# A change to a kernel

A Trainium2 kernel in Tile for eight cores. Each change is traced through the code before it is run; then its result is given, and at the end why.

## The inputs

From the reference program:

~~~python
D_MODEL = 1024
BATCH = 1
SEQ = 1024
DEPTH = 1
CTX_LEN = 256
GRID_W = 64
N_HEADS = 16
N_KV_HEADS = 4
HEAD_DIM = 64
Q_GROUP = N_HEADS // N_KV_HEADS
WINDOW = 128
BLOCK = 128
N_FOURIER_GROUPS = 4
FOURIER_GROUP_DIM = 128
FOURIER_WIDTH = N_FOURIER_GROUPS * FOURIER_GROUP_DIM
D_FF = 2816
ROPE_BASE = 10000.0
AXIS_ROT_DIM = HEAD_DIM // 2
N_MOD = 9
RMS_EPS = 1e-6
NEG_INF = -1e30
ATTN_Q_W = N_HEADS * HEAD_DIM
ATTN_KV_W = N_KV_HEADS * HEAD_DIM
Q_OFF = 0
K_OFF = Q_OFF + ATTN_Q_W
V_OFF = K_OFF + ATTN_KV_W
U_OFF = V_OFF + ATTN_KV_W
GA_OFF = U_OFF + FOURIER_WIDTH
GF_OFF = GA_OFF + D_MODEL
D_IN = GF_OFF + D_MODEL
kernel_name = "hybrid_dit_window_gqa_fnet_macaron"
_drawn_inputs = setup_float32
def setup_float32(seed: int = 0) -> dict:
    key = jax.random.key(0)
    ks = jax.random.split(key, 24)
    f32 = jnp.float32
    def dense(k, shape, fan_in, gain=1.0):
        return jax.random.normal(k, shape, f32) * (gain * fan_in ** -0.5)
    def gain_vec(k, shape):
        return 1.0 + 0.05 * jax.random.normal(k, shape, f32)
    return {
        "x": jax.random.normal(ks[0], (BATCH, SEQ, D_MODEL), f32),
        "c": jax.random.normal(ks[1], (BATCH, D_MODEL), f32),
        "ctx": jax.random.normal(ks[2], (BATCH, CTX_LEN, D_MODEL), f32),
        "c_ctx": jax.random.normal(ks[3], (D_MODEL,), f32),
        "w_ada": dense(ks[4], (DEPTH, D_MODEL, N_MOD * D_MODEL), D_MODEL, 0.5),
        "b_ada": 0.02 * jax.random.normal(ks[5], (DEPTH, N_MOD * D_MODEL), f32),
        "g_ffn1": gain_vec(ks[6], (DEPTH, D_MODEL)),
        "w_ffn1_in": dense(ks[7], (DEPTH, D_MODEL, 2 * D_FF), D_MODEL),
        "w_ffn1_out": dense(ks[8], (DEPTH, D_FF, D_MODEL), D_FF),
        "g_mix": gain_vec(ks[9], (DEPTH, D_MODEL)),
        "w_in": dense(ks[10], (DEPTH, D_MODEL, D_IN), D_MODEL),
        "attn_sink": 0.5 * jax.random.normal(ks[11], (DEPTH, N_HEADS), f32),
        "w_attn_branch": dense(ks[12], (DEPTH, ATTN_Q_W, D_MODEL), ATTN_Q_W),
        "w_fourier_branch": dense(ks[13], (DEPTH, FOURIER_WIDTH, D_MODEL), FOURIER_WIDTH),
        "w_out": dense(ks[14], (DEPTH, D_MODEL, D_MODEL), D_MODEL),
        "g_ffn2": gain_vec(ks[15], (DEPTH, D_MODEL)),
        "w_ffn2_in": dense(ks[16], (DEPTH, D_MODEL, 2 * D_FF), D_MODEL),
        "w_ffn2_out": dense(ks[17], (DEPTH, D_FF, D_MODEL), D_FF),
        "g_final": gain_vec(ks[18], (D_MODEL,)),
    }
def setup_float32(seed=0):
    import zlib
    import numpy as np
    out = dict(_drawn_inputs(seed))
    spreads = {}
    factors = {'ctx': 4.984,
     'b_ada': 3.753,
     'g_ffn1': 7.214,
     'g_mix': 8.0,
     'attn_sink': 8.0,
     'g_ffn2': 7.734}
    for name, (base, spread) in spreads.items():
        noise = np.random.default_rng([zlib.crc32(name.encode()), seed]).standard_normal(out[name].shape)
        drawn = base * np.exp(spread * noise) if base else spread * noise
        out[name] = __import__('jax').numpy.asarray(drawn.astype(out[name].dtype))
    for name, factor in factors.items():
        out[name] = (out[name] * factor).astype(out[name].dtype)
    return out
def setup_inputs():
    return {k: jnp.asarray(v).astype(jnp.bfloat16) for k, v in setup_float32(0).items()}
~~~

## The kernel

This version passes the check below.

~~~python
import numpy as np
import ml_dtypes
import concourse.bass as bass
import concourse.tile as tile
from concourse import mybir
from concourse.libnrt import PhysicalAddress, get_dma_mask_from_physical, logical_to_physical_core_id
F32 = mybir.dt.float32
BF = mybir.dt.bfloat16
ACT = mybir.ActivationFunctionType
ALU = mybir.AluOpType
AX = mybir.AxisListType
EIGHT = ("core_a", "core_b", "hbm")
FOUR = ("core_a", "core_b")
NK = 8
FF = 1408
NFT = 11
SEQ = 1024
LAT = 256
CTX = 64
TOK = LAT + CTX
EPS = 1e-6
LIMIT = 1500000
LNEXP = "natural_log_exp_and_others"
def _phys(arm, logical):
    return PhysicalAddress.from_phys(logical_to_physical_core_id(logical, arm.node_id_4 & 1, trn_type="TRN2"))
def _mask(arm, logical):
    return get_dma_mask_from_physical(arm.pa.phys, _phys(arm, logical).phys)
def _mask_of(arm, src, dst):
    return bin(get_dma_mask_from_physical(_phys(arm, src).phys, _phys(arm, dst).phys)).count("1")
def input_shard_spec():
    return {
        "x": (None, FOUR, None),
        "ctx": (None, FOUR, None),
        "c": (None, EIGHT),
        "c_ctx": (EIGHT,),
        "w_ada": (None, EIGHT, None),
        "w_ffn1_out": (None, "hbm", None),
        "w_ffn2_out": (None, "hbm", None),
        "w_attn_branch": (None, None, "hbm"),
        "w_fourier_branch": (None, None, "hbm"),
        "w_out": (None, "hbm", None),
        "attn_sink": (None, "hbm"),
    }
def _constants():
    b16 = ml_dtypes.bfloat16
    ident = np.eye(128, dtype=np.float32)
    rot = np.zeros((128, 128), np.float32)
    for i in range(64):
        rot[2 * i + 1, 2 * i] = -1.0
        rot[2 * i, 2 * i + 1] = 1.0
    n = np.arange(SEQ)
    inv = 10000.0 ** (-np.arange(0, 32, 2, dtype=np.float64) / 32)
    ang = np.concatenate([(n // 64)[:, None] * inv, (n % 64)[:, None] * inv], axis=1)
    ang = np.repeat(ang.T, 2, axis=0)
    ang = np.concatenate([ang, ang], axis=0)
    cs = np.stack([np.cos(ang), np.sin(ang)], axis=1).astype(np.float32)
    cs = cs.reshape(128, 2, 4, LAT).transpose(2, 0, 1, 3).reshape(4 * 128, 2 * LAT)
    cs = np.repeat(cs.reshape(4, 1, 128, 2 * LAT), 2, axis=1).reshape(8 * 128, 2 * LAT)
    d = np.arange(128)
    fd = 2 * np.pi * np.outer(d, d) / 128
    scale = 1.0 / np.sqrt(128.0 * SEQ)
    dftd = np.concatenate([np.cos(fd), -np.sin(fd)], axis=1) * scale
    fn = 2 * np.pi * (np.outer(n, n) % SEQ) / SEQ
    dn = np.stack([np.cos(fn), np.sin(fn)], axis=0).reshape(2, 8, 128, 4, LAT)
    dn = dn.transpose(3, 2, 1, 0, 4).reshape(4, 1, 128, 8 * 2 * LAT)
    dn = np.repeat(dn, 2, axis=1).reshape(8 * 128, 8 * 2 * LAT)
    q = np.arange(128)[:, None]
    k = np.arange(128)[None, :]
    okl = k >= q
    okr = k <= q
    madd = np.zeros((4, 2, 128, 2, 640), np.float32)
    for j in range(4):
        for b in range(2):
            l = okl if (j, b) != (0, 0) else np.zeros_like(okl)
            r = okr if (j, b) != (3, 1) else np.zeros_like(okr)
            madd[j, :, :, b, 0:128] = np.where(l, 0.0, -1e30)
            madd[j, :, :, b, 256:384] = np.where(r, 0.0, -1e30)
    return {
        "ident": ident.astype(b16),
        "rot": rot.astype(b16),
        "cs": cs,
        "dftd": dftd.astype(b16),
        "dn": dn.astype(b16),
        "madd": madd.reshape(8 * 128, 1280).astype(b16),
    }
def kernel(tc: tile.TileContext, ins: dict, outs: list) -> None:
    nc = tc.nc
    out = outs[0]
    PS = nc.SBUF_PARTITION_STRIDE_BYTES
    C = {k: nc.inline_tensor(v, name="cst_" + k) for k, v in _constants().items()}
    pid = nc.sync.partition_id()
    hpid = pid % 2
    vpid = nc.vector.partition_id()
    vh = vpid % 2
    vj = vpid // 2
    gpid = nc.gpsimd.partition_id()
    w1in, w2in, win = ins["w_ffn1_in"][0], ins["w_ffn2_in"][0], ins["w_in"][0]
    def kp(ap):
        return ap.rearrange("(k p) f -> p k f", p=128)
    with (
        tc.sbuf_pool(name="cst", bufs=1) as cp,
        tc.sbuf_pool(name="wts", bufs=1) as wp,
        tc.sbuf_pool(name="act", bufs=1) as ap_,
        tc.sbuf_pool(name="wrk", bufs=2) as wk,
        tc.psum_pool(name="psb", bufs=2) as pb,
        tc.psum_pool(name="pss", bufs=3) as pq,
        tc.psum_pool(name="pso", bufs=1) as pp_,
        tc.manual_schedule(engines={mybir.EngineType.PE, mybir.EngineType.SP, mybir.EngineType.Activation, mybir.EngineType.DVE}),
    ):
        n_uid = [0]
        def T(pool, shape, dt, name, **kw):
            n_uid[0] += 1
            return pool.tile(shape, dt, name=f"{name}_{n_uid[0]}", tag=kw.pop("tag", name), **kw)
        def sm():
            return T(pq, [128, 512], F32, "sm")
        def smb():
            return T(pq, [128, 512], BF, "smb", tag="sm")
        def big():
            return T(pb, [128, 2, 512], F32, "big")
        SEG = [(0, 128), (128, TOK)]
        r_m1 = T(cp, [128, 8 * 32], F32, "r_m1")
        r_m2 = T(cp, [128, 8 * 112], F32, "r_m2")
        r_y1 = [[T(ap_, [128, 4 * (b - a)], BF, f"r_y1_{a}_{c}") for c in range(2)] for a, b in SEG]
        r_kv = T(ap_, [128, 2560], BF, "r_kv")
        r_u = T(ap_, [128, 2048], BF, "r_u")
        r_f = T(ap_, [128, 512], BF, "r_f")
        r_a = [T(ap_, [128, 512], BF, f"r_a{b}") for b in range(2)]
        r_y2 = [[T(ap_, [128, 512], BF, f"r_y2_{b}_{c}") for c in range(2)] for b in range(2)]
        r_y3 = T(ap_, [128, 1024], BF, "r_y3")
        r_o = [None] + [T(ap_, [128, 1024], BF, f"r_o{r}") for r in range(1, 8)]
        shared = [r_m1, r_m2, *r_y1[0], *r_y1[1], r_kv, r_u, r_f, *r_a, *r_y2[0], *r_y2[1], r_y3, *r_o[1:]]
        xt = T(ap_, [128, 3, 1024], BF, "xt", tag="G1")
        nc.sync.dma_start(xt[:, 0:2, :], ins["x"][0].rearrange("(b p) d -> p b d", p=128))
        cond = T(cp, [128, 2], BF, "cond")
        nc.sync.dma_start(cond[:, 0:1], ins["c"][0].rearrange("(p o) -> p o", o=1))
        nc.sync.dma_start(cond[:, 1:2], ins["c_ctx"][:].rearrange("(p o) -> p o", o=1))
        ident = T(cp, [128, 128], BF, "ident")
        nc.scalar.dma_start(ident[:], C["ident"][:])
        nc.scalar.dma_start(xt[0:64, 2, :], ins["ctx"][0])
        wada_r = ins["w_ada"][0]
        wada = [T(wp, [128, 2304], BF, "wada", bufs=2) for _ in range(4)]
        nc.scalar.dma_start(wada[0][:], wada_r[:, 0:2304])
        rows = T(cp, [128, 128], BF, "rows")
        nc.gpsimd.dma_start(rows[0:72, :], ins["b_ada"][0].rearrange("(r e) -> r e", e=128))
        for i, g in enumerate(("g_ffn1", "g_mix", "g_ffn2")):
            nc.gpsimd.dma_start(rows[72 + 8 * i : 80 + 8 * i, :], ins[g][0].rearrange("(r e) -> r e", e=128))
        GRP = [2, 3, 3, 3]
        inflight, limit = [], [1 << 30]
        def load(dst, src):
            ins_ = nc.sync.dma_start(dst, src).ins
            size = 2 * int(np.prod(dst.shape))
            total = size
            for other, osize in reversed(inflight):
                total += osize
                if total > limit[0]:
                    tc.add_manual_dep(
                        ins_, other.name, mybir.DependencyInfo(mybir.DependencyClass.Sync, mybir.DependencyReason.DATA), reason="loads in flight"
                    )
                    break
            inflight.append((ins_, size))
        def guard(dst, src):
            nc.vector.tensor_copy(dst[0:1], src[0:1])
        def load_in(w, name, tiles, g0, g1):
            for i in range(g0, g1):
                nf, f0 = GRP[i], sum(GRP[:i])
                t = T(wp, [128, NK, 2, nf * 128], BF, f"{name}{i}", tag=f"wfi{i}")
                if i == 1 and name == "w1i":
                    for sd in range(2):
                        guard(t[:, 0, sd, 0:1], mod[:, 0, 0:1])
                for sd in range(2):
                    load(
                        t[:, :, sd, :], kp(w)[:, :, bass.ds(hpid * FF + (sd * 2 * FF + f0 * 128), nf * 128)]
                    )
                tiles.append(t)
        def load_out(w, name):
            v = w.rearrange("(f p) d -> p f d", p=128)
            ta = T(wp, [128, 6, 1024], BF, name + "a", tag="wfoa")
            load(ta[:], v[:, 0:6, :])
            tb = T(wp, [128, 5, 1024], BF, name + "b", tag="wfob")
            load(tb[:], v[:, 6:11, :])
            return [ta[:, f, :] if f < 6 else tb[:, f - 6, :] for f in range(NFT)]
        w1t = []
        load_in(w1in, "w1i", w1t, 0, 1)
        ones = T(cp, [128, 128], BF, "ones")
        nc.vector.memset(ones[:], 1.0)
        mean = T(cp, [128, 128], BF, "mean")
        nc.vector.memset(mean[:], 1.0 / 1024.0)
        epsc = T(cp, [128, 1], F32, "epsc")
        nc.vector.memset(epsc[:], EPS)
        nc.scalar.preload_act_table_set(LNEXP)
        with tc.collective(replica_groups=[list(range(8))], shared_outs=[t[:] for t in shared], sems=24) as cc:
            sem_i = [0]
            def nsem():
                sem_i[0] += 1
                return cc.sems[sem_i[0] - 1]
            POOL = [mybir.EngineType.Pool]
            def send_all(dst, src):
                s = nsem()
                inc = cc.remote_dma_broadcast_einops(
                    dst[:].rearrange("p (r e) -> p r e", r=8), src[:], remote_sem=s, repeat="R p e -> S p R e"
                )
                cc.wait_inc(s, inc, acquire=[dst[:]])
            def send_pair(moves):
                sems = [nsem() for _ in moves]
                for arm in tc.SwitchCoreId(POOL, n=128):
                    pa = arm.pa
                    peer = PhysicalAddress.from_phys(pa.phys ^ 1)
                    for (dst, src), s in zip(moves, sems):
                        cc.remote_dma(dst, src, remote_sem=s, pid=peer.pnc, routing_id=peer.rid, dma_engine_mask=0xFFFF)
                for (dst, src), s in zip(moves, sems):
                    cc.wait_inc(s, 16, acquire=[dst])
            def send_column(dst, src, n):
                s = nsem()
                for arm in tc.SwitchCoreId(POOL, n=256):
                    lg = arm.logical
                    me, first = lg % 8, lg - lg % 8
                    free = 0xFFFF
                    tr = []
                    order = sorted(range(me % 2, 8, 2), key=lambda r: bin(_mask(arm, first + r)).count("1"))
                    for r in order:
                        can = _mask(arm, first + r) & free
                        mine = [e for e in range(16) if can >> e & 1][:4]
                        m = sum(1 << e for e in mine)
                        free &= ~m
                        to = _phys(arm, first + r)
                        tr.append(
                            bass.RemoteDMATransfer(
                                dma_engine_mask=m, srcs=[src], alu_op=bass.HOSTGEN_ALU_COPY,
                                dsts=[bass.Dst(dst[:, (me // 2) * n : (me // 2) * n + n], rid=to.rid, pnc=to.pnc, write_sem=s.sem)],
                            )
                        )
                    cc.remote_dma_fused(tr)
                cc.wait_inc(s, 16, acquire=[dst])
            silf = T(cp, [128, 2], F32, "silf")
            nc.scalar.activation(silf[:], cond[:], ACT.Exp, scale=-1.0)
            silc = T(cp, [128, 4], BF, "silc")
            def silu_cond():
                nc.vector.tensor_scalar(silf[:], silf[:], 1.0, None, ALU.add)
                nc.vector.reciprocal(silf[:], silf[:])
                nc.vector.tensor_tensor(out=silf[:], in0=silf[:], in1=cond[:], op=ALU.mult)
                nc.vector.tensor_copy(silc[:, 0:2], silf[:])
                nc.vector.tensor_tensor(out=silc[:, 2:4], in0=silf[:], in1=silc[:, 0:2], op=ALU.subtract)
            vec = T(cp, [128, 96], F32, "vec")
            mod = T(cp, [128, 72, 2], F32, "mod")
            def ada_mm(mps, t0, a, b):
                for t in range(a, b):
                    w = wada[t // 18]
                    nc.tensor.matmul(mps[:, 4 * (t - t0) : 4 * (t - t0) + 4], w[:, (t % 18) * 128 : (t % 18) * 128 + 128], silc[:], start=True, stop=True)
            def ada_send(mps, t0, t1, recv, nm):
                n = 2 * (t1 - t0)
                ms = T(cp, [128, n], F32, nm)
                nc.vector.tensor_reduce(
                    out=ms[:].rearrange("p (t s) -> p t s", s=2), in_=mps[:, 0 : 2 * n].rearrange("p (t l s) -> p t s l", l=2, s=2), axis=AX.X, op=ALU.add
                )
                send_all(recv, ms)
            def ada_recv(t0, t1, recv):
                nc.vector.tensor_reduce(
                    out=mod[:, t0:t1, :].rearrange("p t s -> p (t s)"), in_=recv[:].rearrange("p (r e) -> p e r", r=8), axis=AX.X, op=ALU.add
                )
                nc.vector.tensor_tensor(
                    out=mod[:, t0:t1, :], in0=mod[:, t0:t1, :], in1=vec[:, t0:t1].unsqueeze(2).broadcast_to([128, t1 - t0, 2]), op=ALU.add
                )
            def gscale(idx, g, nm):
                gs = T(cp, [128, 8, 2], F32, nm)
                nc.vector.scalar_tensor_tensor(
                    out=gs[:], in0=mod[:, 8 * idx : 8 * idx + 8, :], scalar=1.0,
                    in1=vec[:, 72 + 8 * g : 80 + 8 * g].unsqueeze(2).broadcast_to([128, 8, 2]), op0=ALU.add, op1=ALU.mult,
                )
                return gs
            def gate(idx, nm):
                t = T(cp, [128, 8, 2], F32, nm)
                nc.vector.tensor_scalar(t[:], mod[:, 8 * idx : 8 * idx + 8, :], 0.5, None, ALU.mult)
                return t
            hT = T(ap_, [128, NK, TOK], BF, "hT")
            xT = T(ap_, [128, NK, TOK], F32, "xT")
            def rstd(o_, ms):
                nc.scalar.activation(o_, ms, ACT.Ln, bias=epsc[:])
                nc.scalar.activation(o_, o_, ACT.Exp, scale=-0.5)
            def squares(st, xs, d, n):
                m = xs.shape[1]
                sq = T(wk, [128, 1280], BF, "sq")
                sv = sq[:, 0 : m * n].rearrange("p (e n) -> p e n", e=m)
                nc.scalar.activation(sv, xs, ACT.Square)
                for e in range(m):
                    nc.tensor.matmul(st[:, 0:n], mean[:], sv[:, e, :], start=d + e == 0, stop=d + e == NK - 1)
            def apply_norm(st, x, gs, sh, hout, a, b):
                n = b - a
                rs = T(wk, [128, TOK], F32, "rsb", bufs=1)
                rstd(rs[:, 0:n], st[:, 0:n])
                la, lb = min(a, LAT), min(b, LAT)
                for k in range(NK):
                    t = T(wk, [128, TOK], F32, "tn", bufs=4)
                    nc.vector.tensor_tensor(out=t[:, 0:n], in0=x[:, k, a:b], in1=rs[:, 0:n], op=ALU.mult)
                    if k % 3 == 1 and n < TOK:
                        nc.vector.tensor_scalar(hout[:, k, la:lb], t[:, 0 : lb - a], gs[:, k, 0:1], sh[:, k, 0:1], ALU.mult, ALU.add)
                    else:
                        nc.scalar.activation(hout[:, k, la:lb], t[:, 0 : lb - a], ACT.Identity, bias=sh[:, k, 0:1], scale=gs[:, k, 0:1])
                    if b > LAT:
                        nc.gpsimd.tensor_scalar(hout[:, k, LAT:b], t[:, LAT - a : n], gs[:, k, 1:2], sh[:, k, 1:2], ALU.mult, ALU.add)
            st = T(pp_, [128, 512], F32, "po")
            mps = None
            for k in range(NK):
                tr = smb()
                for b in range(3):
                    n = 128 if b < 2 else 64
                    nc.tensor.transpose(tr[:, b * 128 : b * 128 + n], xt[:n, b, k * 128 : k * 128 + 128], ident[:n, :n])
                nc.vector.tensor_copy(xT[:, k, :], tr[:, 0:TOK])
                if k == 1:
                    silu_cond()
                if k % 2:
                    squares(st, xT[:, k - 1 : k + 1, :], k - 1, TOK)
                if k == 5:
                    mps = T(pb, [128, 2, 512], F32, "big")
                    ada_mm(mps[:, 0, :], 0, 0, 16)
                    ada_send(mps[:, 0, :], 0, 16, r_m1, "ms1")
            vps = smb()
            nc.tensor.transpose(vps[:, 0:96], rows[0:96, :], ident[0:96, 0:96])
            nc.vector.tensor_copy(vec[:], vps[:, 0:96])
            ada_recv(0, 16, r_m1)
            gs1 = gscale(1, 0, "gs1")
            load_in(w1in, "w1i", w1t, 1, 3)
            load(wada[1][:], wada_r[:, 2304:4608])
            load_in(w1in, "w1i", w1t, 3, 4)
            apply_norm(st, xT, gs1, mod[:, 0:8, :], hT, 0, TOK)
            def gemm1(wt, h, a, b, put, between):
                n = b - a
                def mm(ps, gi, i, sd, k):
                    nc.tensor.matmul(ps[:, sd, 0:n], wt[gi][:, k, sd, i * 128 : i * 128 + 128], h[:, k, a:b], start=k == 0, stop=k == NK - 1)
                def post(ps, f):
                    sl = T(wk, [128, TOK], F32, "sl", tag="tn", bufs=4)
                    nc.scalar.activation(sl[:, 0:n], ps[:, 0, 0:n], ACT.Silu)
                    nc.vector.tensor_tensor(out=put(f), in0=sl[:, 0:n], in1=ps[:, 1, 0:n], op=ALU.mult)
                def psum(i):
                    return big() if i % 2 or n > 128 else sm()[:, 0:256].rearrange("p (s n) -> p s n", s=2)
                two = [big(), big()]
                for k in range(NK):
                    for i in range(2):
                        for sd in range(2):
                            mm(two[i], 0, i, sd, k)
                for i in range(2):
                    post(two[i], i)
                f = 2
                for gi in range(1, 4):
                    for i in range(GRP[gi]):
                        between(f)
                        ps = psum(f)
                        for sd in range(2):
                            for k in range(NK):
                                mm(ps, gi, i, sd, k)
                        post(ps, f)
                        f += 1
            a1 = T(ap_, [128, NFT, TOK], BF, "a1", tag="G2")
            mp2 = sm()
            late_mod = []
            def rest_of_ada(f):
                if f == 5:
                    ada_mm(mp2, 16, 16, 36)
                if f == 7:
                    ada_mm(mp2, 16, 36, 54)
                if f == 8:
                    ada_mm(mp2, 16, 54, 72)
                    ada_send(mp2, 16, 72, r_m2, "ms2")
                if f == 10:
                    ada_recv(16, 72, r_m2)
                    gt1, gs2, gt2 = gate(2, "gt1"), gscale(4, 1, "gs2"), gate(5, "gt2")
                    gs3, gt3 = gscale(7, 2, "gs3"), gate(8, "gt3")
                    late_mod.extend([gt1, gs2, gt2, gs3, gt3])
            load(wada[2][:], wada_r[:, 4608:6912])
            load(wada[3][:], wada_r[:, 6912:9216])
            limit[0] = LIMIT
            w1o = load_out(ins["w_ffn1_out"][0], "w1o")
            wm = [T(wp, [128, NK, n], BF, f"wm{i}", tag=f"wfi{i}") for i, n in enumerate((512, 768, 768))]
            pieces = [(0, 0, 1536, 256, 256), (0, 256, 1024, 128, 128), (0, 384, 1280, 128, 128)]
            pieces += [(1, 128 * t + 64 * g, 256 * g + 64 * t, 64, 512) for g in range(2) for t in range(4)]
            pieces += [(1, 512, 2048, 256, 512), (2, 0, 2304, 256, 512), (2, 256, 3072, 512, 512)]
            for i, dst, src, n, hs in pieces:
                if i == 1:
                    limit[0] = LIMIT // 2
                load(wm[i][:, :, dst : dst + n], kp(win)[:, :, bass.ds(hpid * hs + src, n)])
            def wcol(k, col, n=128):
                i = 0 if col < 512 else 1 if col < 1280 else 2
                o = col - (0, 512, 1280)[i]
                return wm[i][:, k, o : o + n]
            rot = T(cp, [128, 128], BF, "rot")
            load(rot[:], C["rot"][:])
            cs = T(cp, [128, 2, LAT], F32, "cs")
            load(cs[:], C["cs"][bass.ds(pid * 128, 128), :].rearrange("p (c n) -> p c n", c=2))
            dftd = T(cp, [128, 256], BF, "dftd")
            load(dftd[:], C["dftd"][:])
            madd = T(cp, [128, 2, 640], BF, "madd")
            load(madd[:], C["madd"][bass.ds(pid * 128, 128), :].rearrange("p (b n) -> p b n", b=2))
            sink = T(cp, [128, 8], BF, "sink")
            load(sink[:], ins["attn_sink"][0:1, :].broadcast_to([128, 8]))
            gfin = T(cp, [128, 1024], BF, "gfin")
            load(gfin[:], ins["g_final"][:].rearrange("(o d) -> o d", o=1).broadcast_to([128, 1024]))
            gemm1(w1t, hT, 0, TOK, lambda f: a1[:, f, :], rest_of_ada)
            gt1, gs2, gt2, gs3, gt3 = late_mod
            nc.scalar.preload_act_table_set(LNEXP)
            hM = T(ap_, [128, NK, TOK], BF, "hT")
            def norm_mix(si):
                a, b = SEG[si]
                st = T(pp_, [128, 512], F32, "po")
                for c in range(2):
                    xs = xT[:, 4 * c : 4 * c + 4, a:b]
                    nc.vector.tensor_tensor(out=xs, in0=xs, in1=r_y1[si][c][:].rearrange("p (e n) -> p e n", e=4), op=ALU.add)
                    squares(st, xs, 4 * c, b - a)
                    yield
                apply_norm(st, xT, gs2, mod[:, 24:32, :], hM, a, b)
                yield
            norms = [norm_mix(si) for si in range(2)]
            for si, (a, b) in enumerate(SEG):
                n = b - a
                s1 = [T(ap_, [128, 4, n], BF, f"s1_{si}_{c}") for c in range(2)]
                for c in range(2):
                    for e in range(4):
                        d = 4 * c + e
                        ps = sm()
                        for f in range(NFT):
                            nc.tensor.matmul(ps[:, 0:n], w1o[f][:, d * 128 : d * 128 + 128], a1[:, f, a:b], start=f == 0, stop=f == NFT - 1)
                        if e % 2 == 0:
                            sf = T(wk, [128, 512], F32, "sf", tag="yf")
                            sv = sf[:, 0 : 2 * n].rearrange("p (e n) -> p e n", e=2)
                        for lo, hi, i in [(a, min(b, LAT), 0)] + ([(LAT, b, 1)] if b > LAT else []):
                            nc.scalar.activation(sv[:, e % 2, lo - a : hi - a], ps[:, lo - a : hi - a], ACT.Copy, scale=gt1[:, d, i : i + 1])
                        if e % 2:
                            nc.vector.tensor_copy(s1[c][:, e - 1 : e + 1, :], sv)
                            nc.vector.tensor_tensor(out=xT[:, d - 1 : d + 1, a:b], in0=xT[:, d - 1 : d + 1, a:b], in1=sv, op=ALU.add)
                        if si == 1 and d in (2, 3, 5):
                            next(norms[0])
                    if si == 1 and c == 0:
                        send_pair([(r_y1[1][0][:], s1[0][:].rearrange("p e n -> p (e n)"))])
                if si == 0:
                    send_pair([(r_y1[0][c][:], s1[c][:].rearrange("p e n -> p (e n)")) for c in range(2)])
                else:
                    send_pair([(r_y1[1][1][:], s1[1][:].rearrange("p e n -> p (e n)"))])
            def proj(ps, col, a, b):
                for k in range(NK):
                    nc.tensor.matmul(ps, wcol(k, col), hM[:, k, a:b], start=k == 0, stop=k == NK - 1)
            def rope(ps, m, blk, outs):
                cb = [cs[:, i, 128 * blk : 128 * blk + 128].unsqueeze(1).broadcast_to([128, m, 128]) for i in range(2)]
                v = lambda ap: ap.rearrange("p (t n) -> p t n", n=128)
                raw = T(wk, [128, 512], BF, "raw", bufs=1)
                nc.scalar.copy(raw[:, 0 : 128 * m], ps)
                pr = sm()
                nc.tensor.matmul(pr[:, 0 : 128 * m], rot[:], raw[:, 0 : 128 * m], start=True, stop=True)
                t1 = T(wk, [128, 512], F32, "rt1", bufs=1)
                nc.vector.tensor_tensor(out=v(t1[:, 0 : 128 * m]), in0=v(ps), in1=cb[0], op=ALU.mult)
                t2 = T(wk, [128, 512], F32, "rt2", bufs=1)
                nc.vector.tensor_tensor(out=v(t2[:, 0 : 128 * m]), in0=v(pr[:, 0 : 128 * m]), in1=cb[1], op=ALU.mult)
                nc.vector.tensor_tensor(out=outs, in0=v(t1[:, 0 : 128 * m]), in1=v(t2[:, 0 : 128 * m]), op=ALU.add)
            s_kv = T(ap_, [128, 640], BF, "s_kv", tag="s1_1_0")
            s_u = T(ap_, [128, 2, LAT], BF, "s_u", tag="s1_1_1")
            kloc = T(ap_, [128, 512], BF, "kloc")
            vl = T(ap_, [128, 4, 2, 64], BF, "vl")
            vc = T(ap_, [128, 2, 2, 64], BF, "vc")
            qT = T(ap_, [128, 2, 4, 128], BF, "qT")
            def kv(blk):
                a = 128 * blk
                pv = sm()
                for k in range(NK):
                    nc.tensor.matmul(pv[:, 0:128], hM[:, k, a : a + 128], wcol(k, 384), start=k == 0, stop=k == NK - 1)
                nc.scalar.copy(s_kv[:, 2 * a + 128 : 2 * a + 256], pv[:, 0:128])
                nc.vector.tensor_copy(vl[:, 1 + blk, :, :].rearrange("p g d -> p (g d)"), s_kv[:, 2 * a + 128 : 2 * a + 256])
                pk = sm()
                proj(pk[:, 0 : 128 + CTX * blk], 256, a, a + 128 + CTX * blk)
                if blk:
                    nc.vector.tensor_copy(s_kv[:, 512:576], pk[:, 128:192])
                return pk
            def krope(pk, blk):
                a = 128 * blk
                rope(pk[:, 0:128], 1, blk, kloc[:, 128 + a : 256 + a].unsqueeze(1))
                nc.vector.tensor_copy(s_kv[:, 2 * a : 2 * a + 128], kloc[:, 128 + a : 256 + a])
            def uu(blk):
                a = 128 * blk
                pu = sm()
                for i in range(2):
                    proj(pu[:, 128 * i : 128 * i + 128], 128 * i, a, a + 128)
                nc.scalar.copy(s_u[:, :, a : a + 128], pu[:, 0:256].rearrange("p (e n) -> p e n", e=2))
            def qq(blk):
                pq_ = sm()
                for t in range(4):
                    proj(pq_[:, 128 * t : 128 * t + 128], 512 + 128 * t, 128 * blk, 128 * blk + 128)
                return pq_
            gts = [T(ap_, [128, 4, LAT], BF, f"gates{w}") for w in range(2)]
            def gate_mm(w, blk):
                ps = sm()
                for m in range(4):
                    proj(ps[:, 128 * m : 128 * m + 128], 1024 + 512 * w + 128 * m, 128 * blk, 128 * blk + 128)
                return ps
            pgs = {}
            def gate_part(w, m):
                if m == 0:
                    pgs[w] = sm()
                proj(pgs[w][:, 128 * m : 128 * m + 128], 1024 + 512 * w + 128 * m, 128, 256)
                if m == 3:
                    gate_act(pgs[w], w, 1)
            def gate_act(ps, w, blk):
                nc.scalar.activation(gts[w][:, :, 128 * blk : 128 * blk + 128], ps[:].rearrange("p (m n) -> p m n", m=4), ACT.Tanh, scale=0.5)
            pk = kv(0)
            uu(0)
            krope(pk, 0)
            pqa = qq(0)
            next(norms[1])
            next(norms[1])
            rope(pqa[:], 4, 0, qT[:, 0, :, :])
            next(norms[1])
            pg0 = gate_mm(0, 0)
            gate_act(pg0, 0, 0)
            pg0 = gate_mm(1, 0)
            gate_act(pg0, 1, 0)
            pk = kv(1)
            pc = sm()
            proj(pc[:, 0:CTX], 384, LAT, TOK)
            nc.scalar.copy(s_kv[:, 576:640], pc[:, 0:CTX])
            krope(pk, 1)
            send_column(r_kv[:], s_kv[:], 640)
            uu(1)
            send_column(r_u[:], s_u[:].rearrange("p e n -> p (e n)"), 512)
            pqb = qq(1)
            rope(pqb[:], 4, 1, qT[:, 1, :, :])
            kvs = r_kv[:].rearrange("p (j s) -> p j s", j=4)
            kctx = T(ap_, [128, 4, 64], BF, "kctx")
            vctx = T(ap_, [128, 4, 64], BF, "vctx")
            kcf = kctx[:].rearrange("p j n -> p (j n)")
            vcf = vctx[:].rearrange("p j n -> p (j n)")
            offl = 256 + ((vj + 3) % 4) * 640
            offr = ((vj + 1) % 4) * 640
            nc.vector.tensor_copy(kloc[:, 0:128], r_kv[:, bass.ds(offl, 128)])
            nc.vector.tensor_copy(kctx[:], kvs[:, :, 512:576])
            nc.vector.tensor_copy(kloc[:, 384:512], r_kv[:, bass.ds(offr, 128)])
            nc.vector.tensor_copy(vctx[:], kvs[:, :, 576:640])
            nc.vector.tensor_copy(vl[:, 0, :, :].rearrange("p g d -> p (g d)"), r_kv[:, bass.ds(offl + 128, 128)])
            nc.vector.tensor_copy(vl[:, 3, :, :].rearrange("p g d -> p (g d)"), r_kv[:, bass.ds(offr + 128, 128)])
            def vc_unit():
                for i in range(2):
                    tp = smb()
                    nc.tensor.transpose(tp[:, 0:128], vcf[:, 128 * i : 128 * i + 128], ident[:])
                    nc.vector.tensor_copy(vc[:, i, :, :].rearrange("p g d -> p (g d)"), tp[:, 0:128])
            nsk = T(cp, [128, 8], F32, "nsk")
            nc.vector.tensor_scalar(nsk[:], sink[:], -1.0, None, ALU.mult)
            mn = T(ap_, [128, 16], F32, "mn")
            zs = T(ap_, [128, 16], F32, "zs")
            es = T(ap_, [128, 16], F32, "es")
            aT = [T(ap_, [128, 4, 128], BF, f"aT{b}") for b in range(2)]
            heads = [(b, g, t) for b in range(2) for g in range(2) for t in range(4)]
            col = [8 * b + 2 * t + g for b, g, t in heads]
            jks, pm, pT, po = {}, {}, {}, {}
            def score(i):
                b, g, t = heads[i]
                lo, hi = 64 * g, 64 * g + 64
                ps = big()
                lw = qT[lo:hi, b, t, :]
                nc.tensor.matmul(ps[:, 0, 0:320], lw, kloc[lo:hi, 128 * b : 128 * b + 320], start=True, stop=True)
                nc.tensor.matmul(ps[:, 1, 0:64], lw, kloc[lo:hi, 128 * b + 320 : 128 * b + 384], start=True, stop=True)
                nc.tensor.matmul(ps[:, 1, 64:320], lw, kcf[lo:hi, :], start=True, stop=True)
                jk = T(wk, [128, 2, 320], F32, "jk", tag="sq")
                nc.vector.tensor_tensor_reduce(
                    out=jk[:], in0=ps[:, :, 0:320], in1=madd[:, b, :].rearrange("p (s n) -> p s n", s=2), scale=-0.125,
                    scalar=nsk[:, 4 * g + t : 4 * g + t + 1], op0=ALU.add, op1=ALU.min, accum_out=mn[:, col[i] : col[i] + 1],
                )
                jks[i] = jk
            def expo(i):
                jk = jks[i]
                pm[i] = T(wk, [128, 640], BF, "pm", bufs=3)
                nc.scalar.activation(
                    pm[i][:], jk[:].rearrange("p s n -> p (s n)"), ACT.Exp, bias=mn[:, col[i] : col[i] + 1], scale=-1.0, accum_out=zs[:, col[i] : col[i] + 1]
                )
            def flip(i):
                tp = T(pq, [128, 640], BF, "smt", tag="sm")
                for kb in range(5):
                    nc.tensor.transpose(tp[:, 128 * kb : 128 * kb + 128], pm[i][:, 128 * kb : 128 * kb + 128], ident[:])
                pT[i] = T(wk, [128, 640], BF, "pT", bufs=3)
                (nc.scalar.copy if i % 2 else nc.vector.tensor_copy)(pT[i][:], tp[:])
            def value(i):
                b, g, t = heads[i]
                if i % 8 == 0:
                    po[b] = T(pp_, [128, 512], F32, "po")
                for kb in range(5):
                    vv = vl[:, b + kb, g, :] if kb < 3 else vc[:, kb - 3, g, :]
                    o_ = 128 * t + 64 * g
                    nc.tensor.matmul(po[b][:, o_ : o_ + 64], pT[i][:, 128 * kb : 128 * kb + 128], vv, start=kb == 0, stop=kb == 4)
            osb = {}
            def finish(b):
                c8 = slice(8 * b, 8 * b + 8)
                sv = sink[:].rearrange("p (g t) -> p t g", g=2)
                nc.vector.tensor_tensor(out=es[:, c8].rearrange("p (t g) -> p t g", g=2), in0=mn[:, c8].rearrange("p (t g) -> p t g", g=2), in1=sv, op=ALU.add)
                nc.scalar.activation(es[:, c8], es[:, c8], ACT.Exp)
                nc.vector.tensor_tensor(out=zs[:, c8], in0=zs[:, c8], in1=es[:, c8], op=ALU.add)
                nc.vector.reciprocal(zs[:, c8], zs[:, c8])
                osb[b] = T(wk, [128, 512], BF, "osb", tag="raw", bufs=1)
                nc.vector.tensor_tensor(
                    out=osb[b][:].rearrange("p (c d) -> p c d", d=64), in0=po[b][:].rearrange("p (c d) -> p c d", d=64),
                    in1=zs[:, c8].unsqueeze(2).broadcast_to([128, 8, 64]), op=ALU.mult,
                )
            def turn(b):
                tp = smb()
                for t in range(4):
                    nc.tensor.transpose(tp[:, 128 * t : 128 * t + 128], osb[b][:, 128 * t : 128 * t + 128], ident[:])
                nc.scalar.copy(aT[b][:].rearrange("p t n -> p (t n)"), tp[:])
                send_pair([(r_a[b][:], aT[b][:].rearrange("p t n -> p (t n)"))])
            dn = T(wp, [128, 8, 2, LAT], BF, "dn", tag="wfoa")
            waf = T(wp, [128, 12, 512], BF, "waf", tag="wfi3")
            wat = waf[:, 0:8, :]
            wft = waf[:, 8:12, :]
            wot = T(wp, [128, 4, 1024], BF, "wot", tag="wfob")
            w2t, w2o = [], []
            def late_loads():
                load(dn[:], C["dn"][bass.ds(pid * 128, 128), :].rearrange("p (t c n) -> p t c n", t=8, c=2))
                wa_r = ins["w_attn_branch"][0]
                for o in range(2):
                    for g in range(2):
                        base = (hpid * 512 if o == 0 else (1 - hpid) * 512) + g * 256
                        load(
                            wat[64 * g : 64 * g + 64, 4 * o : 4 * o + 4, :],
                            wa_r[bass.ds(base, 256), :].rearrange("(t d) c -> d t c", d=64),
                        )
                wf_r = ins["w_fourier_branch"][0]
                for o in range(2):
                    base = hpid * 256 if o == 0 else (1 - hpid) * 256
                    load(wft[:, 2 * o : 2 * o + 2, :], wf_r[bass.ds(base, 256), :].rearrange("(t p) c -> p t c", p=128))
                load(wot[:], ins["w_out"][0].rearrange("(t p) c -> p t c", p=128))
                load_in(w2in, "w2i", w2t, 0, 4)
                w2o.extend(load_out(ins["w_ffn2_out"][0], "w2o"))
            us = r_u[:].rearrange("p (j e n) -> p j e n", j=4, e=2)
            z = T(ap_, [128, 8, 2, 256], BF, "z", tag="G1")
            fT = T(ap_, [128, 2, LAT], BF, "fT")
            def four_a(t):
                ps = sm()
                for e in range(2):
                    nc.tensor.matmul(ps[:, 256 * e : 256 * e + 256], us[:, t // 2, e, 128 * (t % 2) : 128 * (t % 2) + 128], dftd[:], start=True, stop=True)
                (nc.scalar.copy if t % 2 else nc.vector.tensor_copy)(z[:, t, :, :].rearrange("p e n -> p (e n)"), ps[:])
            pfb = {}
            def four_b(e, t0, t1):
                if t0 == 0:
                    pfb[e] = sm()
                for t in range(t0, t1):
                    for sd in range(2):
                        nc.tensor.matmul(pfb[e][:, 0:LAT], z[:, t, e, 128 * sd : 128 * sd + 128], dn[:, t, sd, :], start=t + sd == 0, stop=t + sd == 8)
                if t1 == 8:
                    nc.scalar.copy(fT[:, e, :], pfb[e][:, 0:LAT])
                    if e == 1:
                        send_pair([(r_f[:], fT[:].rearrange("p e n -> p (e n)"))])
            yT = T(ap_, [128, 4, LAT], BF, "yT")
            rfv = r_f[:].rearrange("p (e n) -> p e n", e=2)
            rav = [r[:].rearrange("p (t n) -> p t n", t=4) for r in r_a]
            accs = {}
            def merge_part(b, kind, first, last):
                bs = slice(128 * b, 128 * b + 128)
                ps = sm()
                for m in range(4):
                    for i in range(4):
                        if kind == 2:
                            w, rhs = wft, (fT[:, i, bs] if i < 2 else rfv[:, i - 2, bs])
                        else:
                            w, rhs = wat[:, 4 * kind : 4 * kind + 4, :], (rav[b] if kind else aT[b])[:, i, :]
                        nc.tensor.matmul(ps[:, 128 * m : 128 * m + 128], w[:, i, 128 * m : 128 * m + 128], rhs, start=i == 0, stop=i == 3)
                v = lambda ap: ap.rearrange("p (m n) -> p m n", m=4)
                if first:
                    accs[b] = T(wk, [128, 512], F32, "yf")
                    dst = accs[b]
                else:
                    dst = T(wk, [128, 512], F32, "rt1", bufs=1)
                nc.vector.scalar_tensor_tensor(out=v(dst[:]), in0=gts[kind == 2][:, :, bs], scalar=1.0, in1=v(ps[:]), op0=ALU.add, op1=ALU.mult)
                if not first:
                    nc.vector.tensor_tensor(out=yT[:, :, bs] if last else v(accs[b][:]), in0=v(dst[:]), in1=v(accs[b][:]), op=ALU.add)
            x2 = xT
            s2 = [[T(ap_, [128, 4, 128], BF, f"s2_{b}_{c}", tag=f"s1_0_{c}") for c in range(2)] for b in range(2)]
            def wo(b, c):
                bs = slice(128 * b, 128 * b + 128)
                ps = sm()
                for e in range(4):
                    d = 4 * c + e
                    for m in range(4):
                        nc.tensor.matmul(ps[:, 128 * e : 128 * e + 128], wot[:, m, 128 * d : 128 * d + 128], yT[:, m, bs], start=m == 0, stop=m == 3)
                for e in range(4):
                    d = 4 * c + e
                    pe = ps[:, 128 * e : 128 * e + 128]
                    nc.scalar.activation(s2[b][c][:, e, :], pe, ACT.Copy, scale=gt2[:, d, 0:1])
                xs = x2[:, 4 * c : 4 * c + 4, bs]
                nc.vector.tensor_tensor(out=xs, in0=xs, in1=s2[b][c][:], op=ALU.add)
                if c == 1:
                    send_pair([(r_y2[b][i][:], s2[b][i][:].rearrange("p e n -> p (e n)")) for i in range(2)])
            h2 = T(ap_, [128, NK, LAT], BF, "h2", tag="hT")
            def norm_ffn2(b):
                a = 128 * b
                st = sm()
                for c in range(2):
                    xs = x2[:, 4 * c : 4 * c + 4, a : a + 128]
                    nc.vector.tensor_tensor(out=xs, in0=xs, in1=r_y2[b][c][:].rearrange("p (e n) -> p e n", e=4), op=ALU.add)
                    squares(st, xs, 4 * c, 128)
                    yield
                apply_norm(st, x2, gs3, mod[:, 48:56, :], h2, a, a + 128)
                yield
            fill = [lambda: vc_unit()]
            fill += [lambda w=w, m=m: gate_part(w, m) for w in range(2) for m in range(4)]
            fill += [lambda t=t: four_a(t) for t in range(8)]
            fill += [lambda e=e, t=t: four_b(e, t, t + 2) for e in range(2) for t in range(0, 8, 2)]
            nfill = [0]
            def do_fill(n):
                while nfill[0] < min(n, len(fill)):
                    fill[nfill[0]]()
                    nfill[0] += 1
            norms2 = [norm_ffn2(b) for b in range(2)]
            for i in range(19):
                if 0 <= i - 2 < 16:
                    flip(i - 2)
                if i < 16:
                    score(i)
                if 0 <= i - 3 < 16:
                    value(i - 3)
                do_fill(int((i + 1) * 1.7))
                if i < 16:
                    expo(i)
                if i == 4:
                    guard(dn[:, 0, 0, 0:1], r_u[:, 0:1])
                    late_loads()
                if i == 10:
                    finish(0)
                if i == 11:
                    turn(0)
                if i == 14:
                    merge_part(0, 0, True, False)
                if i == 16:
                    merge_part(0, 1, False, False)
            finish(1)
            nc.scalar.preload_act_table_set(LNEXP)
            merge_part(0, 2, False, True)
            turn(1)
            merge_part(1, 2, True, False)
            wo(0, 0)
            wo(0, 1)
            merge_part(1, 0, False, False)
            next(norms2[0])
            next(norms2[0])
            merge_part(1, 1, False, True)
            next(norms2[0])
            nc.scalar.preload_act_table_set("silu_and_others")
            wo(1, 0)
            wo(1, 1)
            a2 = T(ap_, [128, NFT, LAT], BF, "a2", tag="G2")
            offs = [(1 - vh) * 128, vh * 128]
            gemm1(w2t, h2, 0, 128, lambda f: a2[:, f, bass.ds(offs[0], 128)], lambda f: next(norms2[1]) if f in (3, 4, 5) else None)
            x2b = T(ap_, [128, NK, 128], BF, "x2b", tag="yT")
            nc.vector.tensor_copy(x2b[:], x2[:, :, bass.ds(vh * 128, 128)])
            x2r = T(wp, [128, 1024], F32, "x2r", tag="wada", bufs=2)
            gbc = T(wp, [128, 1024], F32, "gbc", tag="wada", bufs=2)
            dg = T(ap_, [128, 8, 128], BF, "dg", tag="gates0")
            nc.vector.tensor_tensor(
                out=dg[:], in0=ident[:].unsqueeze(1).broadcast_to([128, 8, 128]), in1=gt3[:, :, 0:1].broadcast_to([128, 8, 128]), op=ALU.mult
            )
            def own_rows(f):
                if f not in (5, 7):
                    return
                i = f // 6
                tp = smb()
                for k in range(4):
                    nc.tensor.transpose(tp[:, 128 * k : 128 * k + 128], x2b[:, 4 * i + k, :], ident[:])
                nc.scalar.copy(x2r[:, 512 * i : 512 * i + 512], tp[:])
                pg = sm()
                nc.tensor.matmul(pg[:], ones[:], dg[:, 4 * i : 4 * i + 4, :].rearrange("p k n -> p (k n)"), start=True, stop=True)
                nc.scalar.copy(gbc[:, 512 * i : 512 * i + 512], pg[:])
            gemm1(w2t, h2, 128, 256, lambda f: a2[:, f, bass.ds(offs[1], 128)], own_rows)
            nc.scalar.preload_act_table_set(LNEXP)
            s3 = T(wk, [128, 1024], BF, "s3", tag="rt2", bufs=1)
            for i in range(2):
                sl = slice(512 * i, 512 * i + 512)
                ps = sm()
                for f in range(NFT):
                    nc.tensor.matmul(ps[:], a2[:, f, 0:128], w2o[f][:, sl], start=f == 0, stop=f == NFT - 1)
                nc.vector.tensor_tensor(out=s3[:, sl], in0=ps[:], in1=gbc[:, sl], op=ALU.mult)
            send_pair([(r_y3[:], s3[:])])
            nc.gpsimd.tensor_tensor(out=x2r[:], in0=x2r[:], in1=r_y3[:], op=ALU.add)
            x3 = gbc
            cuts = [(0, 512), (512, 768), (768, 1024)]
            s4 = T(ap_, [128, 3], F32, "s4")
            for i, (a, b) in enumerate(cuts):
                sl = slice(a, b)
                ps = sm()
                for f in range(NFT):
                    nc.tensor.matmul(ps[:, 0 : b - a], a2[:, f, 128:256], w2o[f][:, sl], start=f == 0, stop=f == NFT - 1)
                nc.vector.tensor_tensor(out=x3[:, sl], in0=ps[:, 0 : b - a], in1=gbc[:, sl], op=ALU.mult)
                nc.vector.tensor_tensor(out=x3[:, sl], in0=x3[:, sl], in1=x2r[:, sl], op=ALU.add)
                jq = T(wk, [128, 1280], BF, "sq")
                nc.scalar.activation(jq[:, 0 : b - a], x3[:, sl], ACT.Square, accum_out=s4[:, i : i + 1])
                nc.gpsimd.tensor_tensor(out=x3[:, sl], in0=x3[:, sl], in1=gfin[:, sl], op=ALU.mult)
            r4 = T(ap_, [128, 1], F32, "r4")
            nc.vector.tensor_reduce(out=r4[:], in_=s4[:], axis=AX.X, op=ALU.add)
            nc.scalar.activation(r4[:], r4[:], ACT.Ln, bias=epsc[:], scale=1.0 / 1024.0)
            nc.scalar.activation(r4[:], r4[:], ACT.Exp, scale=-0.5)
            o = T(ap_, [128, 1024], BF, "o", tag="qT")
            nc.vector.tensor_scalar(o[:, 0:512], x3[:, 0:512], r4[:], None, ALU.mult)
            nc.scalar.activation(o[:, 512:1024], x3[:, 512:1024], ACT.Copy, scale=r4[:])
            fin = [None] + [nsem() for _ in range(7)]
            for arm in tc.SwitchCoreId(POOL, n=256):
                lg = arm.logical
                me, first = lg % 8, lg - lg % 8
                to = _phys(arm, first)
                if me:
                    cc.remote_dma(r_o[me][:], o[:], remote_sem=fin[me], pid=to.pnc, routing_id=to.rid, dma_engine_mask=_mask(arm, first))
                else:
                    for r in range(1, 8):
                        cc.wait_inc(fin[r], _mask_of(arm, first + r, first), acquire=[r_o[r][:]])
        opid = nc.partition_id()
        with tc.If(opid == 0):
            for r in range(8):
                eng = nc.sync if r % 2 == 0 else nc.scalar
                eng.dma_start(out[0, 128 * r : 128 * r + 128, :], (r_o[r] if r else o)[:])
~~~

## The check

Each version is built for the chip and then run in the instruction-level simulator with its race detector on. The run must end, and the outputs must be finite and agree with the reference within bounds. A version can fail by a data race, a semaphore race, a deadlock, NaN or inf, wrong values, a read of memory that it has not written, or a refusal by the build. The simulator fills memory that was never written with NaN and refuses most reads of bytes that still belong to an earlier tile. Tile gives a tile its slot at its first write; tiles of one tag take their slots in the order in which the code first writes them, while other ready work may be reordered; a deadlock over slots is found when the kernel is built.

## Change 1, to the kernel above

~~~diff
--- before.py
+++ after.py
@@ -276,13 +276,17 @@
             def rstd(o_, ms):
                 nc.scalar.activation(o_, ms, ACT.Ln, bias=epsc[:])
                 nc.scalar.activation(o_, o_, ACT.Exp, scale=-0.5)
-            def squares(st, xs, d, n):
+            def square(xs, n):
                 m = xs.shape[1]
-                sq = T(wk, [128, 1280], BF, "sq")
+                sq = T(wk, [128, 1280], BF, "sq", bufs=3)
                 sv = sq[:, 0 : m * n].rearrange("p (e n) -> p e n", e=m)
                 nc.scalar.activation(sv, xs, ACT.Square)
-                for e in range(m):
+                return sv
+            def add_means(st, sv, d, n):
+                for e in range(sv.shape[1]):
                     nc.tensor.matmul(st[:, 0:n], mean[:], sv[:, e, :], start=d + e == 0, stop=d + e == NK - 1)
+            def squares(st, xs, d, n):
+                add_means(st, square(xs, n), d, n)
             def apply_norm(st, x, gs, sh, hout, a, b):
                 n = b - a
                 rs = T(wk, [128, TOK], F32, "rsb", bufs=1)
@@ -298,23 +302,25 @@
                     if b > LAT:
                         nc.gpsimd.tensor_scalar(hout[:, k, LAT:b], t[:, LAT - a : n], gs[:, k, 1:2], sh[:, k, 1:2], ALU.mult, ALU.add)
             st = T(pp_, [128, 512], F32, "po")
-            mps = None
-            for k in range(NK):
-                tr = smb()
-                for b in range(3):
-                    n = 128 if b < 2 else 64
-                    nc.tensor.transpose(tr[:, b * 128 : b * 128 + n], xt[:n, b, k * 128 : k * 128 + 128], ident[:n, :n])
-                nc.vector.tensor_copy(xT[:, k, :], tr[:, 0:TOK])
-                if k == 1:
+            trs = []
+            for k0, k1 in ((0, 3), (3, 6), (6, 8)):
+                tr = T(pq, [128, 3, TOK], BF, "trx", tag="sm")
+                for k in range(k0, k1):
+                    for b in range(3):
+                        n = 128 if b < 2 else 64
+                        nc.tensor.transpose(tr[:, k - k0, b * 128 : b * 128 + n], xt[:n, b, k * 128 : k * 128 + 128], ident[:n, :n])
+                trs.append((k0, k1, tr))
+            mps = T(pb, [128, 2, 512], F32, "big")
+            ada_mm(mps[:, 0, :], 0, 0, 16)
+            vps = T(pb, [128, 512], BF, "vps", tag="big")
+            nc.tensor.transpose(vps[:, 0:96], rows[0:96, :], ident[0:96, 0:96])
+            for k0, k1, tr in trs:
+                nc.vector.tensor_copy(xT[:, k0:k1, :], tr[:, 0 : k1 - k0, :])
+                add_means(st, square(xT[:, k0:k1, :], TOK), k0, TOK)
+                if k0 == 0:
                     silu_cond()
-                if k % 2:
-                    squares(st, xT[:, k - 1 : k + 1, :], k - 1, TOK)
-                if k == 5:
-                    mps = T(pb, [128, 2, 512], F32, "big")
-                    ada_mm(mps[:, 0, :], 0, 0, 16)
+                if k0 == 3:
                     ada_send(mps[:, 0, :], 0, 16, r_m1, "ms1")
-            vps = smb()
-            nc.tensor.transpose(vps[:, 0:96], rows[0:96, :], ident[0:96, 0:96])
             nc.vector.tensor_copy(vec[:], vps[:, 0:96])
             ada_recv(0, 16, r_m1)
             gs1 = gscale(1, 0, "gs1")
@@ -553,7 +559,7 @@
                 nc.tensor.matmul(ps[:, 0, 0:320], lw, kloc[lo:hi, 128 * b : 128 * b + 320], start=True, stop=True)
                 nc.tensor.matmul(ps[:, 1, 0:64], lw, kloc[lo:hi, 128 * b + 320 : 128 * b + 384], start=True, stop=True)
                 nc.tensor.matmul(ps[:, 1, 64:320], lw, kcf[lo:hi, :], start=True, stop=True)
-                jk = T(wk, [128, 2, 320], F32, "jk", tag="sq")
+                jk = T(wk, [128, 2, 320], F32, "jk", tag="sq", bufs=3)
                 nc.vector.tensor_tensor_reduce(
                     out=jk[:], in0=ps[:, :, 0:320], in1=madd[:, b, :].rearrange("p (s n) -> p s n", s=2), scale=-0.125,
                     scalar=nsk[:, 4 * g + t : 4 * g + t + 1], op0=ALU.add, op1=ALU.min, accum_out=mn[:, col[i] : col[i] + 1],
@@ -780,7 +786,7 @@
                     nc.tensor.matmul(ps[:, 0 : b - a], a2[:, f, 128:256], w2o[f][:, sl], start=f == 0, stop=f == NFT - 1)
                 nc.vector.tensor_tensor(out=x3[:, sl], in0=ps[:, 0 : b - a], in1=gbc[:, sl], op=ALU.mult)
                 nc.vector.tensor_tensor(out=x3[:, sl], in0=x3[:, sl], in1=x2r[:, sl], op=ALU.add)
-                jq = T(wk, [128, 1280], BF, "sq")
+                jq = T(wk, [128, 1280], BF, "sq", bufs=3)
                 nc.scalar.activation(jq[:, 0 : b - a], x3[:, sl], ACT.Square, accum_out=s4[:, i : i + 1])
                 nc.gpsimd.tensor_tensor(out=x3[:, sl], in0=x3[:, sl], in1=gfin[:, sl], op=ALU.mult)
             r4 = T(ap_, [128, 1], F32, "r4")
~~~

### Trace

1. The diff, in order.
 - `squares` is split into `square` (ScalarE Square into tag `sq`, now `bufs=3`, returning the view `sv`) and `add_means` (PE accumulation into `st`).
 - The first phase is rewritten. Eight `smb()` tiles become three `trx` tiles `[128, 3, TOK]` BF under tag `sm`. `mps` with `ada_mm` and the `vps` transpose move ahead of the evacuation loop. `vps` moves to tag `big`. The loop copies, squares and accumulates per group, with `silu_cond()` at `k0 == 0` and `ada_send` at `k0 == 3`.
 - `jk` in `score` gets `bufs=3` on tag `sq`.
 - `jq` in the last loop gets `bufs=3` on tag `sq`.

2. The split and its shapes. With groups (0,3), (3,6), (6,8), `m` is 3, 3, 2 and `n` is 320, so `m * n` is 960, 960, 640. All are at most 1280, the `sq` width. `add_means` takes `sv.shape[1]`, which is 3, 3, 2, so `d + e` runs 0..2, 3..5, 6..7. `start` is true only at 0 and `stop` only at 7. Each of the eight chunks enters the sum once, and `st` holds 320 fp32, which is 1280 bytes of one bank. In `norm_mix` the call `squares(st, xs, 4 * c, b - a)` still gives four chunks of 128 or 192. The arithmetic of the mean is unchanged.

3. The `trx` tiles. 3 × 320 × 2 = 1920 bytes, under the 2048 of a bank. Transpose outputs start at element 320(k−k0) + 128b, for example 0, 128, 256, 320, ..., 896, and 896 + 64 = 960 is the end. All starts are even and the run lengths are 128 or 64, so the 2-byte transposes fill whole aligned words, which is the condition the Trainium skill gives under PSUM for each element to land at its own address. Could a transpose clearing the bank's bits hurt a neighbour? Nothing accumulates in these banks at that time; `st` is in tag `po`.

4. Slots. Tag `sm` has `bufs=3`, and there are exactly three `trx` tiles; in the code, PE's writes of all three come before DVE's read of the first. No fourth `sm` tile is requested before those are read: the next `sm` user is `mp2 = sm()`, first written at `f == 5` of `gemm1`. Tag `big` has two slots of two banks: `mps` takes one and `vps` the other. `two = [big(), big()]` comes after the reads of both (`ada_send`'s reduce and the copy to `vec`). PSUM remains 4 + 3 + 1 = 8 banks. No cycle over slots appears here.

5. The partial read of the last group. `tr[:, 0 : k1 - k0, :]` with (6, 8) reads rows 0 and 1 only, 640 elements, all written by k = 6 and 7. For b = 2 the transpose input is `xt[:64, 2, ...]` and the output is 64 columns on 128 partitions. No unwritten column is read.

6. The moved `ada_mm(mps[:, 0, :], 0, 0, 16)`. Its matmul is `nc.tensor.matmul(mps[...], w[...], silc[:], start=True, stop=True)`, so it reads `wada[0]` and `silc`. `wada[0]` is loaded by `nc.scalar.dma_start(wada[0][:], ...)` well before. Who writes `silc`? Only `silu_cond`: `nc.vector.tensor_copy(silc[:, 0:2], silf[:])` and the subtract into `silc[:, 2:4]`. The definition emits nothing; the code writes when it is called.
 - Old order: `silu_cond()` at k = 1, `ada_mm` at k = 5, so the write came first.
 - New order: `ada_mm` is called after the transposes and before `for k0, k1, tr in trs`; the single `silu_cond()` call is inside that loop, at `k0 == 0`.
 So at the moment the sixteen matmuls are traced, `silc` has no writer at all.

7. Could the dependency tracking still order it correctly? Dependencies follow from the access history as instructions are traced. A read traced before a write gives the later write a write-after-read edge on the matmuls; it gives the matmuls no wait on the write. PE is also in `manual_schedule`, with the matmuls placed before any `add_means`. So the matmuls take `silc` as it is, and the two writes to `silc` in DVE's `silu_cond` are held until after them. No other line fills `silc`: `T(cp, [128, 4], BF, "silc")` only names the tile, and no memset touches it. The tile does not even have a slot at that read, as a slot comes with the first write. All sixteen matmuls, t = 0 to t = 15, read the same four unwritten columns.

8. Consequence. The bytes read are never-written memory, which the simulator holds as NaN; carried on, `ms1`, `r_m1`, `mod` and then `hT` would be NaN. The unwritten read is the earlier event on every schedule.

9. Remaining places. `vps` reads `rows[0:96, :]`, written by the four gpsimd loads (72 + 24 rows) before it, and `ident`, so that move is sound. `ada_send` at `k0 == 3` follows `ada_mm` in the trace. `silu_cond` reads `silf` and `cond`, both written earlier.

10. Space. Tag `sq` has a slot of 2560 bytes (`[128, 1280]` BF and `[128, 2, 320]` F32 alike), so a third slot adds 2560 bytes a partition. All three requests carry `bufs=3`, so the tag is consistent. This is small growth against about 208 KiB. The Exp reads in `expo` follow `score` as before.

11. Weighing. The shapes, banks, slots and accumulation flags close. The one fault is certain: `ada_mm` reads `silc` before the code's only write to it. The forecast is a read of a tile that was never written, met before any NaN could reach an output. A refusal by the builder for a tile with no slot would be the same read caught earlier.

Verdict before the run: it reads memory that it has not written, or goes out of bounds (chance of passing: 3 in 100).

### Result

The version read memory that it had not written, or went out of bounds.

~~~text
concourse.bass_interp.WorkerFailure: Worker process crashed during simulation: 1 (exit code 1), 2 (exit code 1), 3 (exit code 1), 4 (exit code 1), 5 (exit code 1), 6 (exit code 1), 7 (exit code 1), 8 (exit code 1)
Worker 1 raised RuntimeError: Attempt to read data for sbuf tensor silc_37_179 (id: 42) accessed memory that's uninitialized
(The other workers' errors are in this exception's `raised`, and on stderr.)
~~~

## Why change 1 failed

Another version passed the same check. Against the failing version:

~~~diff
--- before.py
+++ after.py
@@ -310,17 +310,20 @@
                         n = 128 if b < 2 else 64
                         nc.tensor.transpose(tr[:, k - k0, b * 128 : b * 128 + n], xt[:n, b, k * 128 : k * 128 + 128], ident[:n, :n])
                 trs.append((k0, k1, tr))
-            mps = T(pb, [128, 2, 512], F32, "big")
-            ada_mm(mps[:, 0, :], 0, 0, 16)
+            sqs = []
+            for k0, k1, tr in trs:
+                nc.vector.tensor_copy(xT[:, k0:k1, :], tr[:, 0 : k1 - k0, :])
+                sqs.append((k0, square(xT[:, k0:k1, :], TOK)))
+                if k0 == 0:
+                    silu_cond()
+                    mps = T(pb, [128, 2, 512], F32, "big")
+                    ada_mm(mps[:, 0, :], 0, 0, 16)
+                if k0 == 3:
+                    ada_send(mps[:, 0, :], 0, 16, r_m1, "ms1")
             vps = T(pb, [128, 512], BF, "vps", tag="big")
             nc.tensor.transpose(vps[:, 0:96], rows[0:96, :], ident[0:96, 0:96])
-            for k0, k1, tr in trs:
-                nc.vector.tensor_copy(xT[:, k0:k1, :], tr[:, 0 : k1 - k0, :])
-                add_means(st, square(xT[:, k0:k1, :], TOK), k0, TOK)
-                if k0 == 0:
-                    silu_cond()
-                if k0 == 3:
-                    ada_send(mps[:, 0, :], 0, 16, r_m1, "ms1")
+            for k0, sv in sqs:
+                add_means(st, sv, k0, TOK)
             nc.vector.tensor_copy(vec[:], vps[:, 0:96])
             ada_recv(0, 16, r_m1)
             gs1 = gscale(1, 0, "gs1")
~~~

The change moved `ada_mm(mps[:, 0, :], 0, 0, 16)` above the loop that holds the only `silu_cond()` call. Each of the sixteen matmuls takes `silc[:]` as an operand, and the only writers of `silc` are the last two instructions of `silu_cond`: `nc.vector.tensor_copy(silc[:, 0:2], silf[:])` and the subtract into `silc[:, 2:4]`. In the passing kernel `silu_cond()` ran at `k == 1` and `ada_mm` at `k == 5`, so the matmuls depended on those writes. In the failing version the read is traced first, so it can depend on no writer. The message names the tensor: `silc_37_179` "accessed memory that's uninitialized", on worker 1. All eight workers crashed, but the text of the other seven errors is not printed.

The deciding rule comes from the code, with Tile's tracking of accesses in traced order, and the message confirms it.

The repair puts `silu_cond()` and then `mps` and `ada_mm` inside the `k0 == 0` trip. That restores write before read, so it cures the fault. Moving `add_means` into a later loop over `sqs` keeps PE's order as it was: the `add_means` matmuls still come after `ada_mm` and the `vps` transpose.

A chip would be harmed: the modulation product would be formed from whatever bytes lie in that place, since nothing makes PE wait for the SiLU of the condition.

The trace in hindsight. Step 6 decided it: `silc` has no writer when the moved matmuls are traced; the message names that tile. Recounted and right: widths 960, 960, 640 under 1280; 1920 bytes per `trx`; 4 + 3 + 1 banks; 2560 bytes per `sq` slot; 72 + 24 rows. Step 7's remark that the tile does not even have a slot at that read did not amount to a refusal by the build: the build went through, and the simulator read `silc` as an SBUF tensor whose memory was uninitialized. Step 7's account of the reverse edge, DVE held behind the matmuls, was not run, and neither was step 8's NaN path, since the run stopped at the read. The later pass shows the `trx` tiles, the third `sq` slot and `vps` in tag `big` acceptable to the check, as the repair keeps them.

To carry over. When matmuls are hoisted above a loop, list every operand and find the call that writes it; a helper such as `silu_cond` writes where it is called, not where it is defined.
